# A change to a kernel

A Trainium2 kernel in raw Bass. Each change is traced through the code before it is run; then its result is given, and at the end why.

## The inputs

From the reference program:

~~~python
D_MODEL = 1024
BATCH = 1
SEQ = 2048
DEPTH = 1
CHUNK = 64
NORM_EPS = 1e-6
POOL_WIDTH = D_MODEL // 4
POOL_WINDOWS = (2, 4, 8, 16)
POOL_GROUPS = len(POOL_WINDOWS)
POOL_GROUP_DIM = POOL_WIDTH // POOL_GROUPS
ATTN_HEAD_DIM = 64
ATTN_HEADS = D_MODEL // 256
ATTN_V_DIM = 2 * ATTN_HEAD_DIM
ATTN_QK_WIDTH = ATTN_HEADS * 2 * ATTN_HEAD_DIM
ATTN_V_WIDTH = ATTN_HEADS * ATTN_V_DIM
ROPE_THETA = 10000.0
Q_BLOCK = 128
SSM_WIDTH = D_MODEL // 4
SSM_GROUP_DIM = 16
SSM_GROUPS = SSM_WIDTH // SSM_GROUP_DIM
SSM_STATE = 64
DT_MIN = 0.001
DT_MAX = 0.1
IN_WIDTH = POOL_WIDTH + 2 * ATTN_QK_WIDTH + ATTN_V_WIDTH + SSM_WIDTH
N_BRANCHES = 3
MOE_GROUPS = 4
EXPERTS_PER_GROUP = 8
N_EXPERTS = MOE_GROUPS * EXPERTS_PER_GROUP
TOP_K_EXPERT = 2
EXPERT_FF = 512
MOE_BLOCK = 128
kernel_name = "hybrid_chunk_causal_pool_diffattn_s5_hmoe"
~~~

The reference program's inputs, by name, type and shape:

~~~text
x: float32 [1, 2048, 1024]
c: float32 [1, 1024]
positions: int32 [1, 2048]
ada_w: float32 [1, 1024, 6144]
ada_b: float32 [1, 6144]
norm1_g: float32 [1, 1024]
w_in: float32 [1, 1024, 2048]
pool_w: float32 [1, 4, 64, 64]
pool_scale: float32 [1, 256]
q_norm_g: float32 [1, 64]
k_norm_g: float32 [1, 64]
lambda_q1: float32 [1, 64]
lambda_k1: float32 [1, 64]
lambda_q2: float32 [1, 64]
lambda_k2: float32 [1, 64]
subln_g: float32 [1, 128]
lam_re: float32 [1, 16, 64]
lam_im: float32 [1, 16, 64]
log_dt: float32 [1, 16]
b_re: float32 [1, 16, 64, 16]
b_im: float32 [1, 16, 64, 16]
c_re: float32 [1, 16, 16, 64]
c_im: float32 [1, 16, 16, 64]
d_skip: float32 [1, 256]
glu_w: float32 [1, 256, 256]
glu_b: float32 [1, 256]
proj_a: float32 [1, 256, 1024]
proj_b: float32 [1, 512, 1024]
proj_c: float32 [1, 256, 1024]
gate_w: float32 [1, 1024, 3072]
gate_b: float32 [1, 3072]
w_out: float32 [1, 1024, 1024]
norm2_g: float32 [1, 1024]
router_g_w: float32 [1, 1024, 4]
router_g_b: float32 [1, 4]
router_e_w: float32 [1, 1024, 32]
router_e_b: float32 [1, 32]
moe_w1: float32 [1, 32, 1024, 512]
moe_w3: float32 [1, 32, 1024, 512]
moe_w2: float32 [1, 32, 512, 1024]
~~~

## The kernel

This version passes the check below. Parts that the changes do not touch are left out, as marked.

~~~python
import math
from contextlib import ExitStack
import numpy as np
import concourse.bass as bass
from concourse import mybir
F32 = mybir.dt.float32
F32R = mybir.dt.float32r
I32 = mybir.dt.int32
U32 = mybir.dt.uint32
ALU = mybir.AluOpType
ACT = mybir.ActivationFunctionType
AX = mybir.AxisListType.X
P = 128
T = 2048
D = 1024
KD = D // P
# ... lines 17 to 19 left out
HEADS = 4
# ... lines 21 to 28 left out
IN_W = C0 + SSM_W
LAMBDA_INIT = 0.8 - 0.6 * math.exp(-0.3 * 0)
NEG = -1e30
GROUPS = 16
SL = 8
# ... lines 34 to 72 left out
        self.eng, self.sem, self.n = eng, sem, 0
# ... lines 74 to 78 left out
class Stage:
    def __init__(self, nc, name):
        self.nc, self.name, self.ctx, self.sems = nc, name, ExitStack(), []
# ... lines 82 to 85 left out
    def sb(self, name, shape, dt=F32):
        return self.ctx.enter_context(self.nc.sbuf_tensor(f"{self.name}_{name}", shape, dt))
    def ps(self, name, shape):
        return self.ctx.enter_context(self.nc.psum_tensor(f"{self.name}_{name}", shape, F32))
    def sem(self, name):
        s = self.ctx.enter_context(self.nc.semaphore(f"{self.name}_{name}"))
        self.sems.append(s)
        return s
# ... lines 94 to 104 left out
def whole_turns(nc, link, ang, tmp):
# ... lines 106 to 108 left out
    link(nc.vector.tensor_scalar(tmp, tmp, magic, None, ALU.subtract))
# ... lines 110 to 119 left out
def gate_plan():
    wanted = [7] * 4 + [5] * 4 + [3] * 8
    first, last = KD, 2 * KD
    slots, placed, owed = [], first, 0
    total = 12 * KD
    for i in range(NT):
        n = i // 4 + 2
        row = []
        for j in range(n):
            owed += wanted[i] / n
            room = KD - placed % KD
            take = min(int(owed + 1e-6), room, total - last - placed)
            if i == NT - 1 and j == n - 1:
                take = min(total - last - placed, room)
            row.append(take)
            placed += take
# ... lines 136 to 142 stand in the diff
    first_fill, slots = gate_plan()
    reached = [first_fill]
    for row in slots:
        reached.append(reached[-1] + sum(row))
    def units_by(i):
        return reached[i + 1] // KD
    pairs = [(i, c, min(512, (i + 1) * P - c * 512), c == i // 4) for i in range(NT) for c in range(i // 4 + 1)]
    first_pair = [next(n for n, u in enumerate(pairs) if u[0] == i) for i in range(NT)] + [len(pairs)]
    turn_units = [(i, c, min(4, i + 1 - 4 * c)) for i in range(NT) for c in range(i // 4 + 1)]
    NP = len(pairs)
    def turns_before(item):
        return item // NT * NP + first_pair[item % NT]
    def scored_in(step, ahead):
        return ahead[step:step + 2] if step % 2 == 0 else []
# ... lines 157 to 163 stand in the diff
        o = s.sb("o", [P, NT, P])
        osq = s.sb("osq", [P, P])
        zero = s.sb("zero", [P, P])
        raw, w_hi, w_lo = wt["raw"], wt["w_hi"], wt["w_lo"]
        gates = s.sb("gates", [P, 2, 512])
# ... lines 169 to 171 left out
        mx = s.sb("mx", [P, RING, 2, 4])
        nm = s.sb("nm", [P, RING, 2])
        den = s.sb("den", [P, RING, 2])
        rec = s.sb("rec", [P, RING, 2])
        ss = s.sb("ss", [P, NT])
# ... lines 177 to 183 stand in the diff
        with nc.Block() as block:
            @block.sync
            def _(sp):
                def load_v(h):
                    sp.dma_start(vT[:], g["zT"][h + V0 // P]).then_inc(q["v_ready"], 16)
                def load_qk(h, t):
                    at = slice(t * 512, (t + 1) * 512)
                    for to, frm, first in ((q_hi, "qk_hi", 0), (k_hi, "qk_hi", HEADS), (q_lo, "qk_lo", 0), (k_lo, "qk_lo", HEADS)):
                        sp.dma_start(to[:, at].bitcast(F32), g[frm][h + first, :, at]).then_inc(qk_ready[t], 16)
                def load_w(c):
                    at = c % (HEADS * CH) * P
# ... lines 195 to 203 left out
                load_v(0)
                for t in range(1, TB):
                    load_qk(0, t)
                for h in range(HEADS):
                    for u in range(NU):
                        if u == units_by(NT - 3):
                            sp.wait_ge(q["scored"], 2 * NP * (h + 1))
                            if h + 1 < HEADS:
                                for t in range(TB):
                                    load_qk(h + 1, t)
                            else:
                                sp.dma_start(late_hi[:].bitcast(F32), g["late_hi"][:, :, 0:512]).then_inc(q["late"], 16)
                                sp.dma_start(late_lo[:].bitcast(F32), g["late_lo"][:, :, 0:512]).then_inc(q["late"], 16)
                        if u == NU - 1:
                            y_hi, y_lo = S[:, (NT * h + NT - 1) % RING, 0, :], S[:, (NT * h + NT - 1) % RING, 1, :]
                            sp.wait_ge(q["o_split"], 4 * h + 4)
# ... lines 220 to 235 stand in the diff
                    i, c, width, _ = pairs[p]
                    gp = NP * h + p
                    if c == 0 and i % 4 == 0:
                        pe.wait_ge(qk_ready[i // 4], 64 * (h + 1))
                    if gp >= 2:
                        pe.wait_ge(q["evacuated"], 2 * gp - 2)
                    if h >= 1 and p in (2, 3):
                        pe.wait_ge(q["o_split"], 4 * h)
                    for a, b in ((q_hi, k_hi), (q_hi, k_lo), (q_lo, k_hi)):
                        for m in range(2):
                            own = slice(m * DH, (m + 1) * DH)
# ... lines 247 to 258 left out
                def weigh_v(h, n):
                    i, c, blocks = turn_units[n]
                    if c == 0 and NT * h + i >= 1:
                        pe.wait_ge(q["o_copied"], NT * h + i)
                        pe.wait_ge(q["o_squared"], NT * h + i)
# ... lines 264 to 267 left out
                    mm.then_inc(q["summed"], 1)
                def gate(gn):
                    gu, k = gn // KD, gn % KD
                    c, tb = gu // 2, gu % 2
                    b, at = c % 2, slice(tb * 512, (tb + 1) * 512)
# ... lines 273 to 276 left out
                    pe.matmul(bank[7][:], w_hi[b][:, k, :], h_hi[:, k, at], start=k == 0, stop=False)
                    pe.matmul(bank[7][:], w_hi[b][:, k, :], h_lo[:, k, at], start=False, stop=False)
                    mm = pe.matmul(bank[7][:], w_lo[b][:, k, :], h_hi[:, k, at], start=False, stop=k == KD - 1)
                    if k == KD - 1:
                        mm.then_inc(q["gate_summed"], 1)
                def turn_v(h):
                    pe.wait_ge(q["v_ready"], 16 * (h + 1))
                    for t in range(TB):
# ... lines 285 to 288 left out
                        for j in range(4):
                            mm = pe.transpose(bank[4 + t % 2][:, j * P:(j + 1) * P],
                                              vT[:, t * 512 + j * P:t * 512 + (j + 1) * P], const(g, "ident"))
                        mm.then_inc(q["v_turned"], 1)
                done = 0
                for h in range(HEADS):
# ... lines 295 to 329 left out
                    for c in range(4):
                        pe.wait_ge(q["o_normed"], 4 * h + c + 1)
                        for j in range(4):
                            mm = pe.transpose(bank[c][:, j * P:(j + 1) * P], o[:, 4 * c + j, :], const(g, "ident"))
                        mm.then_inc(q["o_turned"], 1)
# ... lines 335 to 338 left out
            def _(act):
# ... lines 340 to 351 left out
                def exps(item, m):
# ... lines 353 to 356 left out
                    nc.scalar.activation(S[:, at, m, :n], S[:, at, m, :n], ACT.Exp, bias=nm[:, at, m:m + 1],
                                         scale=g["q_scale"][:, item // NT, item % NT, m:m + 1], accum_out=den[:, at, m:m + 1]).then_inc(q["exped"], 1)
                def place(h, n):
                    act.wait_ge(q["a_turned"], NP * h + n + 1)
                    if NP * h + n >= 2:
                        act.wait_ge(q["summed"], NP * h + n - 1)
                    b = turn_units[n][2]
                    nc.scalar.copy(aT[:, n % 2, :b, :], bank[4 + n % 2][:, :b * P].rearrange("p (a b) -> p a b", b=P)).then_inc(q["a_placed"], 1)
                def take(item):
                    act.wait_ge(q["summed"], turns_before(item + 1))
                    frm, i, at = bank[6][:, 0:P], item % NT, item % RING
                    nc.scalar.activation(o[:, i, :], frm, ACT.Copy, scale=rec[:, at, 0:1]).then_inc(q["o_copied"], 1)
                    if item >= 1:
                        act.wait_ge(q["o_squared"], item)
                    nc.scalar.activation(osq[:], frm, ACT.Square, scale=rec[:, at, 0:1], accum_out=ss[:, i:i + 1]).then_inc(q["o_squared"], 1)
# ... lines 372 to 376 left out
                act.wait_ge(q["lam_ready"], 1)
                nc.scalar.activation(den[:, 2, :], den[:, 1, :], ACT.Exp).then_inc(q["lam"], 1)
                placed, done = 0, 0
                for h in range(HEADS):
# ... lines 381 to 410 left out
                    act.wait_ge(q["o_squared"], NT * (h + 1))
                    nc.scalar.activation(ss[:], ss[:], ACT.Sqrt, scale=1.0 / P, bias=eps[:]).then_inc(q["o_rooted"], 1)
# ... lines 413 to 419 left out
                    for c in range(4):
                        act.wait_ge(q["o_turned"], 4 * h + c + 1)
                        nc.scalar.activation(S[:, (NT * h + NT - 1) % RING, 0, c * 512:(c + 1) * 512].bitcast(F32R), bank[c][:], ACT.Copy,
                                             scale=gcol[:, 0:1]).then_inc(q["o_placed"], 1)
# ... lines 424 to 428 left out
            def _(dve):
                link = Chain(dve, q["dve_done"])
                def evacuate(h, p):
# ... lines 432 to 435 left out
                    if h >= 1 and p == first_pair[2]:
                        dve.wait_ge(q["y_stored"], 32 * h)
# ... lines 438 to 453 left out
                def scales(item):
                    at = item % RING
                    dve.wait_ge(q["exped"], 2 * item + 2)
                    if item >= RING:
                        dve.wait_ge(q["o_squared"], item - RING + 1)
# ... lines 459 to 470 left out
                def lower(c):
                    dve.wait_ge(q["w_high"], c)
                    nc.vector.tensor_tensor(w_lo[c % 2][:].rearrange("p k n -> p (k n)"), raw[:].rearrange("p k n -> p (k n)"),
                                            w_hi[c % 2][:].rearrange("p k n -> p (k n)").bitcast(F32), ALU.subtract).then_inc(q["w_split"], 1)
# ... lines 475 to 481 left out
                nc.vector.memset(none[:], 0.0).then_inc(q["lam_ready"], 1)
                dve.wait_ge(q["lam"], 1)
# ... lines 484 to 489 left out
                for h in range(HEADS):
# ... lines 491 to 511 left out
                    dve.wait_ge(q["o_rooted"], h + 1)
                    link(nc.vector.reciprocal(ss[:], ss[:]))
                    dve.wait_ge(q["o_copied"], NT * (h + 1))
                    for c in range(4):
                        nc.vector.tensor_tensor(o[:, 4 * c:4 * c + 4, :], o[:, 4 * c:4 * c + 4, :],
                                                ss[:, 4 * c:4 * c + 4].unsqueeze(2).broadcast_to([P, 4, P]), ALU.mult).then_inc(q["o_normed"], 1)
# ... lines 518 to 520 left out
                    for c in range(4):
                        at = slice(c * 512, (c + 1) * 512)
                        slot = (NT * h + NT - 1) % RING
                        dve.wait_ge(q["o_placed"], 4 * h + c + 1)
                        nc.vector.scalar_tensor_tensor(S[:, slot, 1, at].bitcast(F32R), bank[c][:], gcol[:, 0:1], S[:, slot, 0, at],
                                                       ALU.mult, ALU.subtract).then_inc(q["o_split"], 1)
        s.end()
def cols(nc, sp, to, row, n, sem):
    sp.dma_start(to, row.rearrange("a (k p) -> p (a k)", p=P), allow_slow_non_contiguous=True).then_inc(sem, 16)
# ... lines 530 to 534 left out
class GateFill:
    def __init__(self, nc, g, sems, tiles, h_hi, h_lo, c0, count, ring, last=False, crossed=False):
        self.nc, self.g, self.tiles, self.h_hi, self.h_lo = nc, g, tiles, h_hi, h_lo
        self.c0, self.count, self.ring, self.last = c0, count, ring, last
        self.bank = [sems.ps("gate_bank0", [P, 512]), sems.ps("gate_bank1", [P, 512])]
        self.raw_ready, self.w_high, self.w_split = sems.sem("raw_ready"), sems.sem("w_high"), sems.sem("w_split")
        self.summed, self.placed = sems.sem("gate_summed"), sems.sem("gate_placed")
# ... lines 542 to 548 left out
    def load(self, sp, j):
        src = self.g["gate_w"][0].rearrange("(k p) n -> p k n", p=P)
        sp.dma_start(self.tiles["raw"][:], src[:, :, bass.ds((self.c0 + j) * P, P)]).then_inc(self.raw_ready, 16)
# ... lines 552 to 556 left out
    def store(self, sp, u, load=True):
# ... lines 558 to 560 left out
        j, half = self.unit(u)
        at = slice(T // 2 + half * 512, T // 2 + half * 512 + 512)
        sp.dma_start(self.g["gateT"][bass.ds(self.c0 + j, 1), :, at].rearrange("a p n -> p (a n)"),
                     self.tiles["out"][:, u % 2, :]).then_inc(self.stored[u % 2], 16)
# ... lines 565 to 568 left out
    def higher(self, act, j):
# ... lines 570 to 574 left out
        if j >= 2:
            act.wait_ge(self.summed, 2 * (j - 1) + (1 if self.crossed and j == 2 else 0))
        self.nc.scalar.copy(self.tiles["w_hi"][b][:].rearrange("p k n -> p (k n)"),
                            self.tiles["raw"][:].rearrange("p k n -> p (k n)")).then_inc(self.w_high, 1)
    def lower(self, pool, j):
        pool.wait_ge(self.w_high, j + 1)
        b = (self.ring + j + 1) % 3
        self.nc.gpsimd.tensor_tensor(self.tiles["w_lo"][b][:].rearrange("p k n -> p (k n)"), self.tiles["raw"][:].rearrange("p k n -> p (k n)"),
                                     self.tiles["w_hi"][b][:].rearrange("p k n -> p (k n)").bitcast(F32), ALU.subtract).then_inc(self.w_split, 1)
    def out(self, act, u):
        act.wait_ge(self.summed, u + 1)
        if u >= 2:
            act.wait_ge(self.stored[u % 2], 16 * (u // 2))
        self.nc.scalar.activation(self.tiles["out"][:, u % 2, :], self.bank[u % 2][:], ACT.Identity,
                                  bias=self.tiles["gb"][:, self.c0 + self.unit(u)[0]:self.c0 + self.unit(u)[0] + 1]).then_inc(self.placed, 1)
        if u % 2 == 1 and u // 2 + 1 < self.count:
            self.higher(act, u // 2 + 1)
    def group(self, pe, n):
        u, k = n // KD, n % KD
        j, half = self.unit(u)
        high, low = self.h_hi[half], self.h_lo[half]
        b = (self.ring + j) % 3
        if k == 0 and j >= 1:
            pe.wait_ge(self.w_split, j)
        if k == 0 and u >= 2:
            pe.wait_ge(self.placed, u - 1)
        pe.matmul(self.bank[u % 2][:], self.tiles["w_hi"][b][:, k, :], high[:, k, :], start=k == 0, stop=False)
        pe.matmul(self.bank[u % 2][:], self.tiles["w_hi"][b][:, k, :], low[:, k, :], start=False, stop=False)
# ... lines 603 to 620 stand in the diff
        fill = GateFill(nc, g, s, tiles, h_hi, h_lo, 0, 3, 0, crossed=True)
# ... lines 622 to 636 stand in the diff
                fill.store(sp, 0, load=False)
                for u in range(1, 4):
                    fill.store(sp, u)
                for n in range(8):
                    c, tb = n // TB, n % TB
                    at = slice(tb * 512, (tb + 1) * 512)
                    if n == TB:
                        fill.store(sp, 4)
                    sp.wait_ge(y_split, n + 1)
                    sp.dma_start(g["y_hi"][:, c, at], ya_hi[:, c, at].bitcast(F32)).then_inc(y_stored, 16)
                    sp.dma_start(g["y_lo"][:, c, at], ya_lo[:, c, at].bitcast(F32)).then_inc(y_stored, 16)
                fill.store(sp, 5)
                sp.wait_ge(c_ready, 32)
                fill.wait_all(sp)
# ... lines 651 to 657 stand in the diff
            def _(pe):
                for n in range(8):
                    c, tb = n // TB, n % TB
                    if tb == 0:
                        for u in ((0, 1), (2, 3, 4))[c]:
                            if u == 2:
# ... lines 664 to 675 stand in the diff
            def _(act):
                fill.higher(act, 0)
                for n in range(8):
                    c, tb = n // TB, n % TB
# ... lines 680 to 687 stand in the diff
                    act.wait_ge(placed, n + 1)
                    nc.scalar.copy(ya_hi[:, c, at], ya[:, c, at]).then_inc(y_high, 1)
                fill.out(act, 5)
            @block.vector
            def _(dve):
                link = Chain(dve, dve_done)
                def wider(to, frm, by, at=slice(0, P)):
# ... lines 695 to 702 stand in the diff
                        wider(A[:], B[:], 4)
                        wider(B[:], A[:], 8, slice(64, P))
                    else:
# ... lines 706 to 717 stand in the diff
                    dve.wait_ge(y_high, n + 1)
                    nc.vector.tensor_tensor(ya_lo[:, c, at], ya[:, c, at], ya_hi[:, c, at].bitcast(F32), ALU.subtract).then_inc(y_split, 1)
        s.end()
def stage_ssm(nc, g, uc, ycT, last, ahead, tiles, h_hi, h_lo):
    GU = 4
    LEVELS = (SC - 1).bit_length()
    with Stage(nc, "ssm") as s:
# ... lines 725 to 729 left out
        lam = s.sb("lam", [GROUPS, 2, P])
# ... lines 731 to 733 left out
        pw = s.sb("pw", [P, 2, SL + 1, GROUPS])
# ... lines 735 to 753 left out
        bank = [s.ps(f"bank{i}", [P, 512]) for i in range(6)]
        names = ("small dve_done act_done exped exped2 wrapped sined turned placed c_turned ready "
                 "e_ready u_copied u_turned u_placed m_turned m_placed k_summed k_placed v_summed v_placed "
                 "rj_ready r_ready stepped scanned y_summed y_placed m2_ready y_turned skipped squared "
                 "gated gelued glued opened y_high y_split set_up").split()
        q = {n: s.sem(n) for n in names}
        y_stored = [s.sem("y_stored0"), s.sem("y_stored1")]
# ... lines 761 to 763 left out
        fill = GateFill(nc, g, s, tiles, h_hi, h_lo, 3, 21, 0, last=True)
        ahead.update({n: s.kept_sem(n) for n in ("raw_landed", "y_landed", "sg0_landed", "sg1_landed")})
        gateT = g["gateT"].rearrange("(b k) p n -> p k b n", b=3)
        with nc.Block() as block:
            @block.sync
            def _(sp):
                for j, n in enumerate(("lam_re", "lam_im")):
                    for r in range(2):
                        sp.dma_start(lam[:, j, r * 64:(r + 1) * 64], g[n][0]).then_inc(q["small"], 16)
                sp.dma_start(dt[:], g["log_dt"].broadcast_to([P, GROUPS])).then_inc(q["small"], 16)
                for to, names_ in ((q1, ("b_re", "b_im")), (q2, ("b_im", "b_re"))):
                    for r in range(2):
                        sp.dma_start(to[r * 64:(r + 1) * 64], g[names_[r]][0].rearrange("g p c -> p g c")).then_inc(q["small"], 16)
                for m, names_ in enumerate((("c_re", "c_im"), ("c_im", "c_re"))):
                    for r in range(2):
                        sp.dma_start(craw[:, m, :, r * 64:(r + 1) * 64],
                                     g[names_[r]][0].rearrange("(h g) c p -> (g c) h p", h=2)).then_inc(q["small"], 16)
                cols(nc, sp, dcol[:, 0, :], g["d_skip"], 2, q["small"])
                cols(nc, sp, dcol[:, 1, :], g["glu_b"], 2, q["small"])
                sp.dma_start(glu[:], g["glu_w"][0].rearrange("(k p) n -> p k n", p=P)).then_inc(q["small"], 16)
# ... lines 784 to 805 left out
                for n in range(8):
# ... lines 807 to 809 left out
                    sp.dma_start(g["y_hi"][:, 6 + c, at], yc_hi[:, n % 2, :].bitcast(F32)).then_inc(y_stored[n % 2], 16)
                    sp.dma_start(g["y_lo"][:, 6 + c, at], yc_lo[:, n % 2, :].bitcast(F32)).then_inc(y_stored[n % 2], 16)
                    if n in (4, 6):
                        fill.store(sp, 36 + n // 2)
                    if n == 4:
                        sp.wait_ge(y_stored[0], 32)
                        sp.wait_ge(y_stored[1], 32)
# ... lines 817 to 821 left out
                for b in range(2):
                    sp.wait_ge(y_stored[b], 128)
            @block.gpsimd
            def _(pool):
                for j in range(20):
                    fill.lower(pool, j)
            @block.tensor
            def _(pe):
# ... lines 830 to 841 left out
                pe.wait_ge(q["small"], 16 * 16)
# ... lines 843 to 932 left out
            def _(act):
# ... lines 934 to 946 left out
                act.wait_ge(q["small"], 16 * 16)
# ... lines 948 to 952 left out
                nc.scalar.activation(t[5][:], t[4][:], ACT.Sin, scale=-1.0, bias=half_pi[:]).then_inc(q["sined"], 1)
                for u in range(1, 8):
                    fill.out(act, u)
                for tn in range(TURNS):
# ... lines 957 to 967 left out
                    for lv in range(LEVELS):
                        if lv in (2, 4, 6):
                            fill.out(act, 8 + 6 * tn + lv // 2)
                        for gi in range(GU):
                            if LEVELS * tn + lv >= 2:
                                act.wait_ge(q["r_ready"], GU * (LEVELS * tn + lv - 2) + gi + 1)
                            nc.scalar.activation(RJ[:, lv % 2, gi, :], const(g, "swap"), ACT.Copy,
                                                 scale=apt[:, 1, lv, gi:gi + 1]).then_inc(q["rj_ready"], 1)
# ... lines 976 to 997 left out
                for n in range(8):
# ... lines 999 to 1001 left out
                    nc.scalar.activation(b, b, ACT.Sigmoid, scale=G2).then_inc(q["gated"], 1)
# ... lines 1003 to 1006 left out
                def high(n):
                    c, tb = n % 2, n // 2
                    act.wait_ge(q["ready"], n + 1)
                    if n >= 2:
                        act.wait_ge(y_stored[n % 2], 32 * (n // 2))
# ... lines 1012 to 1025 left out
            def _(dve):
# ... lines 1027 to 1154 left out
                def low(n):
                    c, tb = n % 2, n // 2
                    dve.wait_ge(q["y_high"], n + 1)
                    nc.vector.tensor_tensor(yc_lo[:, n % 2, :], ycT[:, c, tb * 512:(tb + 1) * 512], yc_hi[:, n % 2, :].bitcast(F32),
                                            ALU.subtract).then_inc(q["y_split"], 1)
# ... lines 1160 to 1174 left out
def stage_project(nc, g, rooms, h_hi, h_lo, wt):
# ... lines 1176 to 1190 left out
    XR, AR, W = 8, 7, 2 * D
    WARM, LAG = 3, 5
    early = [rooms[i // 4][:, i % 4 * W:(i % 4 + 1) * W] for i in range(AR + 1)]
    sums = early[AR]
# ... lines 1195 to 1200 left out
        c, tb = units[n]
# ... lines 1202 to 1212 left out
    with Stage(nc, "project") as s:
# ... lines 1214 to 1225 left out
        acc = [spare[:, 2 * T:2 * T + D], spare[:, 2 * T + D:3 * T]]
# ... lines 1227 to 1232 left out
        bank = [s.ps(f"bank{i}", [P, 512]) for i in range(8)]
# ... lines 1234 to 1245 left out
        with nc.Block() as block:
            @block.sync
            def _(sp):
# ... lines 1249 to 1262 left out
                def store_row(r):
                    sp.wait_ge(q["row_made"], r + 1)
                    sp.dma_start(g["rows"][r:r + 1, :], acc[r % 2][0:1, :]).then_inc(q["row_stored"], 16)
# ... lines 1266 to 1352 left out
            def _(pool):
                nc.gpsimd.memset(eps[:], EPS).then_inc(q["biased"], 1)
                nc.gpsimd.memset(half_pi[:], math.pi / 2).then_inc(q["biased"], 1)
                nc.gpsimd.memset(one[:], 1.0).then_inc(f["seeded"], 1)
                for i in range(NT):
                    if not on_dve(i):
                        pool.wait_ge(f["reduced"], i + 1)
                        nc.gpsimd.tensor_scalar(x[:, i % XR, :], x[:, i % XR, :], ss[:, i:i + 1], None, ALU.mult).then_inc(f["scaled_pool"], 1)
                pool.wait_ge(q["small"], 16 * 13)
                for j in (0, 2):
                    nc.gpsimd.tensor_scalar(gcol[:, j:j + 1], gcol[:, j:j + 1], DH ** -0.5, None, ALU.mult).then_inc(q["biased"], 1)
                def low(n):
                    m = order[n]
                    pool.wait_ge(q["q_high"], m + 1)
                    nc.gpsimd.tensor_tensor(o_lo[:, m % 2, :].bitcast(F32R), o[:, m % 2, :], o_hi[:, m % 2, :], ALU.subtract).then_inc(q["q_split"], 1)
                for n in range(NU):
                    if not is_z[n]:
                        low(n)
# ... lines 1371 to 1456 left out
            def _(act):
# ... lines 1458 to 1477 left out
                def split(c):
                    if c == 1:
                        act.wait_ge(f["w1_ready"], 16)
                    else:
                        act.wait_ge(q["raw_ready"], 16 * max(1, c))
                    if c >= 2:
                        act.wait_ge(q["summed"], chunk_end(c - 2))
                    nc.scalar.copy(w_hi[c % 2][:].rearrange("p k n -> p (k n)"), raw_of(c).rearrange("p k n -> p (k n)")).then_inc(q["w_high"], 1)
# ... lines 1486 to 1563 left out
            def _(dve):
                link = Chain(dve, q["dve_done"])
                ccol = g["ccol"]
                def split(c):
                    dve.wait_ge(q["w_high"], c + 1)
                    nc.vector.tensor_tensor(w_lo[c % 2][:].rearrange("p k n -> p (k n)"), raw_of(c).rearrange("p k n -> p (k n)"),
                                            w_hi[c % 2][:].rearrange("p k n -> p (k n)").bitcast(F32), ALU.subtract).then_inc(q["w_split"], 1)
# ... lines 1571 to 1577 left out
                def scale(i):
# ... lines 1579 to 1701 left out
def stage_merge_out(nc, g, ahead, lg, r):
# ... lines 1703 to 1711 left out
    with Stage(nc, "out") as s:
# ... lines 1713 to 1732 left out
        bank = [s.ps(f"bank{i}", [P, 512]) for i in range(8)]
# ... lines 1734 to 1787 left out
        with nc.Block() as block:
# ... lines 1789 to 1994 left out
            def _(dve):
# ... lines 1996 to 2018 left out
                    nc.vector.tensor_tensor(to, gate[1], gate[2], ALU.add).then_inc(q["mixed"], 1)
# ... lines 2020 to 2040 left out
                def scale(i):
# ... lines 2042 to 2074 left out
                def route_choice(c):
# ... lines 2076 to 2080 left out
                    tt(r["sm"][:, own], top[:, :, 1], top[:, :, 0], ALU.subtract).then_inc(q["diffed"], 1)
# ... lines 2082 to 2102 left out
            def _(pool):
                first_done(pool)
                nc.gpsimd.memset(wr[:], 0.0).then_inc(q["zeroed"], 1)
                pool.wait_ge(q["rows_ready"], 48)
                for i in range(NT):
                    pool.wait_ge(q["scaled"], i + 1)
                    nc.gpsimd.tensor_tensor(h2[:, i % 2, :], h2[:, i % 2, :], rows[1][:], ALU.add).then_inc(q["shifted"], 1)
        s.end()
def stage_moe(nc, g, r, lg):
# ... lines 2112 to 2120 left out
    with Stage(nc, "moe") as s:
# ... lines 2122 to 2148 left out
        O, M, before = r["hot"], r["picked"], r["before"]
# ... lines 2150 to 2177 left out
        def raw_2(at, k, first=0, n=PW):
            return W[:, bass.ds(at + (W2_AT + k * PW + first), n)]
        def slot(p, first=False):
            return p % R if first else (p + P13) % R
        with nc.Block() as block:
            @block.sync
            def _(sp):
# ... lines 2185 to 2209 left out
                sp.dma_start(row[:], g["rows"][3:4, :].broadcast_to([P, D])).then_inc(q["row_ready"], 16)
# ... lines 2211 to 2318 left out
            def _(act):
# ... lines 2320 to 2333 left out
                def place_x(b):
                    act.wait_ge(q["x_turned"], b + 1)
                    for half in range(2):
                        nc.scalar.copy(xT_hi[:, half * 4:half * 4 + 4, :], xb[half][:].rearrange("p (a n) -> p a n", n=P)).then_inc(q["x_high"], 1)
# ... lines 2338 to 2359 left out
                def turn(b, last=False, final=False):
# ... lines 2361 to 2364 left out
                    if last:
                        act.wait_ge(q["acc_done"], 1)
                        for n in range(4):
                            rows = slice(n * (T // 4), (n + 1) * (T // 4))
                            act.dma_start(g["out"][0][rows, :].rearrange("(p a) n -> p (a n)", p=P),
                                          g["acc"][rows, :].rearrange("(p a) n -> p (a n)", p=P)).then_inc(q["out_stored"], 16)
# ... lines 2371 to 2387 left out
            def _(dve):
                def low_13(b, at, ps, first=False):
                    for p in ps:
                        dve.wait_ge(q["w13_high"], b * P13 + (p + 1))
                        own = slot(p, first)
                        nc.vector.tensor_tensor(w_lo[:, own, :], raw(at, p), w_hi[:, own, :].bitcast(F32), ALU.subtract).then_inc(q["w1_low" if p < 4 else "w3_low"], 1)
                def low_2(b, e, k):
                    dve.wait_ge(q["w2_high"], b * P2 + (k + 1))
                    own = slot(P13 + k)
                    nc.vector.tensor_tensor(w_lo[:, own, :], raw_2(place_2(e), k), w_hi[:, own, :].bitcast(F32), ALU.subtract).then_inc(q["w2_low"], 1)
                def split_x(b):
                    for half in range(2):
                        dve.wait_ge(q["x_high"], b * 2 + (half + 1))
                        part = slice(half * 4, half * 4 + 4)
                        nc.vector.tensor_tensor(xT_lo[:, part, :], xb[half][:].rearrange("p (a n) -> p a n", n=P),
                                                xT_hi[:, part, :].bitcast(F32), ALU.subtract).then_inc(q["x_split"], 1)
# ... lines 2404 to 2410 left out
                def split_h(b):
                    dve.wait_ge(q["h_high"], b * 2 + 2)
                    nc.vector.tensor_tensor(hT_lo[:].rearrange("p k n -> p (k n)"), htb[:, :KS * P],
                                            hT_hi[:].rearrange("p k n -> p (k n)").bitcast(F32), ALU.subtract).then_inc(q["h_split"], 1)
# ... lines 2415 to 2487 left out
                ts(r["blk"][0:1, 288:289], ends[0:1, NE - 1:NE], float(LAST), None, ALU.subtract).then_inc(q["blk_made"], 1)
# ... lines 2489 to 2551 left out
            def _(pool):
# ... lines 2553 to 2560 left out
                def add_rows(b):
# ... lines 2562 to 2566 left out
                    pool.indirect_dma_start(out=g["acc"], out_offset=bass.IndirectOffsetOnAxis(ap=to_row[:, 0:1], axis=0), in_=y[:],
# ... lines 2568 to 2608 left out
INPUTS = ("x c positions ada_w ada_b norm1_g w_in pool_w pool_scale q_norm_g k_norm_g lambda_q1 lambda_k1 lambda_q2 lambda_k2 "
          "subln_g lam_re lam_im log_dt b_re b_im c_re c_im d_skip glu_w glu_b proj_a proj_b proj_c gate_w gate_b w_out norm2_g "
          "router_g_w router_g_b router_e_w router_e_b moe_w1 moe_w3 moe_w2").split()
def program(nc, g):
    g["rows"] = nc.dram_tensor("rows", (4, D), F32, kind="Internal").ap()
    for n in ("y_hi", "y_lo", "mix_hi", "mix_lo"):
        g[n] = nc.dram_tensor(n, (P, KD, T), F32, kind="Internal").ap()
    g["zT"] = nc.dram_tensor("zT", (IN_W // P, P, T), F32, kind="Internal").ap()
    for n in ("qk_hi", "qk_lo"):
        g[n] = nc.dram_tensor(n, (2 * HEADS, P, T), F32, kind="Internal").ap()
    for n in ("late_hi", "late_lo"):
        g[n] = nc.dram_tensor(n, (P, KD, T // 2), F32, kind="Internal").ap()
    g["gateT"] = nc.dram_tensor("gateT", (3 * KD, P, T), F32, kind="Internal").ap()
    g["h2"] = nc.dram_tensor("h2", (T, D), F32, kind="Internal").ap()
    g["acc"] = nc.dram_tensor("acc", (T + P, D), F32, kind="Internal").ap()
    with ExitStack() as keep:
        def sb(name, shape, dt=F32, ctx=keep):
            return ctx.enter_context(nc.sbuf_tensor(name, shape, dt))
        consts_room = ExitStack()
# ... lines 2628 to 2634 stand in the diff
        late_hi, late_lo = shared[:, 0], shared[:, 1]
        with ExitStack() as halves:
            h_hi = [sb("h_hi0", [P, KD, T // 2], F32R, halves),
                    shared[:].rearrange("p a k n -> p (a k n)").rearrange("p (k n) -> p k n", k=KD)]
# ... lines 2639 to 2657 stand in the diff
            with ExitStack() as room:
                ahead = {"raw": sb("out_raw", [P, 8, 512], F32, room), "y_hi": sb("out_y_hi0", [P, KD, 512], F32R, room),
# ... lines 2660 to 2665 stand in the diff
        consts_room.close()
def moe_part(nc, g, ahead, sb):
    r = {"wt": sb("wt", [P, 2, NT]), "dest": sb("dest", [P, 2, NT], U32), "blk": sb("blk", [1, 289], I32), "rb": sb("rb", [P, 36]),
         "eg": sb("eg", [P, NT, 4]), "sm": sb("sm", [P, NT])}
    with nc.sbuf_tensor("routes", [P, 4096], F32) as routes:
# ... lines 2671 to 2673 left out
    spent = CONSTS["half"][0]
# ... lines 2675 to 2677 left out
def kernel(**inputs):
# ... lines 2679 to 2690 left out
    g["out"] = nc.dram_tensor("out", (1, T, D), F32, kind="ExternalOutput").ap()
# ... lines 2692 to 2694 left out
~~~

## The check

Each version is built for the chip and then run in the instruction-level simulator with its race detector on. The run must end, and the outputs must be finite and agree with the reference within bounds. A version can fail by a data race, a semaphore race, a deadlock, NaN or inf, wrong values, a read of memory that it has not written, or a refusal by the build. The simulator fills memory that was never written with NaN and refuses most reads of bytes that still belong to an earlier tile. The race detector takes semaphore waits and drains, with what follows from them, as order. Queue order serves between TensorE's matmuls and transposes, except in the row-tile case below; on another engine it does not order a compute instruction's write after an earlier compute instruction's read, whatever the distance. It also counts as data races, when nothing orders them, two engines on one PSUM bank and 32-partition quadrant, reads included; two matmuls from different row tiles of one tiling mode into one bank and quadrant; and two Pool instructions in which different Q7 cores both read or both write the same 16 partitions, the cores being counted from each operand's start partition. A wait on an engine's compute instruction covers its earlier compute instructions. Most reads of SBUF or PSUM bytes last written under another tensor's name are refused, padding included.

## Change 1, to the kernel above

~~~diff
--- before.py
+++ after.py
@@ -136,7 +136,7 @@
             owed -= take
         slots.append(row)
     return first, slots
-def stage_attention(nc, g, h_hi, h_lo, late_hi, late_lo, wt):
+def stage_attention(nc, g, h_hi, h_lo, late_hi, late_lo, wt, pool_in):
     RING = 3
     CH, NU = 6, 12
     gate_w = g["gate_w"][0].rearrange("(k p) n -> p k n", p=P)
@@ -157,7 +157,8 @@
     with Stage(nc, "att") as s:
         flat = late_hi[:].rearrange("p k n -> p (k n)"), late_lo[:].rearrange("p k n -> p (k n)")
         q_hi, q_lo, k_hi, k_lo = flat[0][:, 0:T], flat[0][:, T:2 * T], flat[1][:, 0:T], flat[1][:, T:2 * T]
-        vT = s.sb("vT", [P, T])
+        s.sb("vT_room", [P, T])
+        vT = pool_in["u0"]
         val = s.sb("val", [P, NT, P])
         S = s.sb("S", [P, RING, 2, T])
         aT = s.sb("aT", [P, 2, 4, P])
@@ -177,7 +178,7 @@
         bank = [s.ps(f"bank{i}", [P, 512]) for i in range(8)]
         names = ("dve_done v_ready raw_ready w_high w_split gate_summed gate_placed "
                  "v_turned v_placed scored evacuated maxed exped scaled weighed a_turned a_placed "
-                 "summed o_copied o_squared o_rooted o_normed o_turned o_placed o_split y_stored lam_ready lam cleared late").split()
+                 "summed o_copied o_squared o_rooted o_normed o_turned o_placed o_split y_stored lam_ready lam cleared late pool_zeroed pool_ready u0_ready").split()
         q = {n: s.sem(n) for n in names}
         gate_stored = [s.sem("gate_stored0"), s.sem("gate_stored1")]
         qk_ready = [s.sem(f"qk_ready{i}") for i in range(TB)]
@@ -220,16 +221,30 @@
                             sp.dma_start(g["y_hi"][:, h + 2, :], y_hi).then_inc(q["y_stored"], 16)
                             sp.dma_start(g["y_lo"][:, h + 2, :], y_lo).then_inc(q["y_stored"], 16)
                         store_gates(NU * h + u)
-                        if u == 1 and h + 1 < HEADS:
+                        if h == 1 and u == 5:
+                            sp.wait_ge(q["pool_zeroed"], 1)
+                            for gr in range(4):
+                                at = slice((gr % 2) * 64, (gr % 2) * 64 + 64)
+                                sp.dma_start(pool_in["w"][at, gr // 2, at], g["pool_w"][0, gr]).then_inc(q["pool_ready"], 16)
+                            cols(nc, sp, pool_in["scale"][:], g["pool_scale"], 2, q["pool_ready"])
+                        if u == 1:
                             sp.wait_ge(q["v_turned"], TB * (h + 1))
-                            load_v(h + 1)
+                            if h + 1 < HEADS:
+                                load_v(h + 1)
+                            else:
+                                sp.dma_start(vT[:], g["zT"][0]).then_inc(q["u0_ready"], 16)
+                                sp.dma_start(g["acc"][T:T + P, :].rearrange("p (a n) -> p a n", n=P), zero[:].unsqueeze(1).broadcast_to([P, KD, P])).then_inc(q["cleared"], 16)
                 sp.wait_ge(q["raw_ready"], 16 * HEADS * CH)
-                sp.dma_start(g["acc"][T:T + P, :].rearrange("p (a n) -> p a n", n=P), zero[:].unsqueeze(1).broadcast_to([P, KD, P])).then_inc(q["cleared"], 16)
                 sp.wait_ge(q["cleared"], 16)
+                sp.wait_ge(q["u0_ready"], 16)
+                sp.wait_ge(q["pool_ready"], 16 * 5)
                 sp.wait_ge(q["late"], 32)
                 for b in range(2):
                     sp.wait_ge(gate_stored[b], 16 * HEADS * CH)
                 sp.wait_ge(q["y_stored"], 32 * HEADS)
+            @block.gpsimd
+            def _(pool):
+                nc.gpsimd.memset(pool_in["w"][:], 0.0).then_inc(q["pool_zeroed"], 1)
             @block.tensor
             def _(pe):
                 def score(h, p):
@@ -603,18 +618,17 @@
         mm = pe.matmul(self.bank[u % 2][:], self.tiles["w_lo"][b][:, k, :], high[:, k, :], start=False, stop=k == KD - 1)
         if k == KD - 1:
             mm.then_inc(self.summed, 1)
-def stage_pool(nc, g, uc, tiles, h_hi, h_lo):
+def stage_pool(nc, g, uc, tiles, h_hi, h_lo, pool_in):
     with Stage(nc, "pooling") as s:
+        first = s.sb("first", [P, 2, 512])
+        s.sb("u0_room", [P, T])
         ya = s.sb("ya", [P, 2, T])
         ya_hi, ya_lo = s.sb("ya_hi", [P, 2, T], F32R), s.sb("ya_lo", [P, 2, T], F32R)
-        ua = s.sb("ua", [P, 2, T])
+        ua = [pool_in["u0"], s.sb("u1", [P, T])]
         A, B = s.sb("A", [P, T]), s.sb("B", [P, T])
-        pw = s.sb("pw", [P, 2, P])
-        ps_col = s.sb("ps_col", [P, 2])
-        first = s.sb("first", [P, 2, 16])
+        pw, ps_col = pool_in["w"], pool_in["scale"]
         bank = [s.ps(f"bank{i}", [P, 512]) for i in range(6)]
-        u_ready = [s.sem("u_ready0"), s.sem("u_ready1")]
-        small, zeroed, c_ready = s.sem("small"), s.sem("zeroed"), s.sem("c_ready")
+        u1_ready, c_ready = s.sem("u1_ready"), s.sem("c_ready")
         dve_done, pooled, mixed, placed = s.sem("dve_done"), s.sem("pooled"), s.sem("mixed"), s.sem("placed")
         y_high, y_split, y_stored = s.sem("y_high"), s.sem("y_split"), s.sem("y_stored")
         h_ready = s.sem("h_ready")
@@ -622,15 +636,9 @@
         with nc.Block() as block:
             @block.sync
             def _(sp):
-                sp.dma_start(ua[:, 0, :], g["zT"][0]).then_inc(u_ready[0], 16)
+                sp.dma_start(ua[1][:], g["zT"][1]).then_inc(u1_ready, 16)
                 sp.dma_start(h_hi[1][:].bitcast(F32), g["late_hi"][:, :, 512:1024]).then_inc(h_ready, 16)
                 sp.dma_start(h_lo[1][:].bitcast(F32), g["late_lo"][:, :, 512:1024]).then_inc(h_ready, 16)
-                cols(nc, sp, ps_col[:], g["pool_scale"], 2, small)
-                sp.wait_ge(zeroed, 1)
-                for gr in range(4):
-                    at = slice((gr % 2) * 64, (gr % 2) * 64 + 64)
-                    sp.dma_start(pw[at, gr // 2, at], g["pool_w"][0, gr]).then_inc(small, 16)
-                sp.dma_start(ua[:, 1, :], g["zT"][1]).then_inc(u_ready[1], 16)
                 fill.load_next(sp, 0)
                 for c in range(2):
                     sp.dma_start(uc[:, c, :], g["zT"][C0 // P + c]).then_inc(c_ready, 16)
@@ -651,7 +659,6 @@
                 sp.wait_ge(y_stored, 256)
             @block.gpsimd
             def _(pool):
-                nc.gpsimd.memset(pw[:], 0.0).then_inc(zeroed, 1)
                 for j in range(3):
                     fill.lower(pool, j)
             @block.tensor
@@ -664,12 +671,10 @@
                                 pe.wait_ge(h_ready, 32)
                             for k in range(KD):
                                 fill.group(pe, u * KD + k)
-                    if n == 0:
-                        pe.wait_ge(small, 16 * 5)
                     pe.wait_ge(pooled, c + 1)
                     if n >= 2:
                         pe.wait_ge(placed, n - 1)
-                    pe.matmul(bank[n % 2][:], pw[:, c, :], ua[:, c, tb * 512:(tb + 1) * 512], start=True, stop=True).then_inc(mixed, 1)
+                    pe.matmul(bank[n % 2][:], pw[:, c, :], ua[c][:, tb * 512:(tb + 1) * 512], start=True, stop=True).then_inc(mixed, 1)
                 for k in range(KD):
                     fill.group(pe, 5 * KD + k)
             @block.scalar
@@ -680,8 +685,6 @@
                     if tb == 0:
                         for u in ((0, 1), (2, 3, 4))[c]:
                             fill.out(act, u)
-                    if n == 0:
-                        act.wait_ge(small, 16 * 5)
                     act.wait_ge(mixed, n + 1)
                     at = slice(tb * 512, (tb + 1) * 512)
                     nc.scalar.activation(ya[:, c, at], bank[n % 2][:], ACT.Copy, scale=ps_col[:, c:c + 1]).then_inc(placed, 1)
@@ -695,8 +698,9 @@
                     link(nc.vector.tensor_copy(to[at, 0:by], frm[at, 0:by]))
                     link(nc.vector.tensor_tensor(to[at, by:], frm[at, by:], frm[at, :T - by], ALU.add))
                 for c in range(2):
-                    dve.wait_ge(u_ready[c], 16)
-                    u = ua[:, c, :]
+                    if c == 1:
+                        dve.wait_ge(u1_ready, 16)
+                    u = ua[c][:]
                     wider(A[:], u, 1)
                     if c == 1:
                         wider(B[:], A[:], 2)
@@ -706,12 +710,12 @@
                         wider(B[:], A[:], 2, slice(64, P))
                     for half, sums in ((slice(0, 64), A), (slice(64, P), B)):
                         cnt = const(g, "cnt")[half, c * 16:(c + 1) * 16]
-                        link(nc.vector.tensor_tensor(first[half, c, :], sums[half, 0:16], cnt, ALU.mult))
-                        link(nc.vector.tensor_tensor(first[half, c, :], first[half, c, :], u[half, 0:16], ALU.subtract))
+                        link(nc.vector.tensor_tensor(first[half, c, 0:16], sums[half, 0:16], cnt, ALU.mult))
+                        link(nc.vector.tensor_tensor(first[half, c, 0:16], first[half, c, 0:16], u[half, 0:16], ALU.subtract))
                         link(nc.vector.scalar_tensor_tensor(u[half, :], sums[half, :], const(g, "width")[half, c:c + 1], u[half, :],
                                                             ALU.mult, ALU.subtract))
-                        link(nc.vector.tensor_copy(u[half, 0:16], first[half, c, :]))
-                    nc.vector.tensor_copy(first[:, c, :], u[:, 0:16]).then_inc(pooled, 1)
+                        link(nc.vector.tensor_copy(u[half, 0:16], first[half, c, 0:16]))
+                    nc.vector.tensor_copy(first[:, c, 0:16], u[:, 0:16]).then_inc(pooled, 1)
                 for n in range(8):
                     c, tb = n // TB, n % TB
                     at = slice(tb * 512, (tb + 1) * 512)
@@ -2628,7 +2632,7 @@
         g["consts"] = consts_room.enter_context(nc.sbuf_tensor("consts", [P, CONST_W], F32, side="right"))
         g["ccol"] = sb("ccol", [P, KD])
         g["gate_bias"], g["att_gcol"] = sb("gate_bias", [P, 3 * KD]), sb("att_gcol", [P, 2])
-        shared_room, weight_room = ExitStack(), ExitStack()
+        shared_room, weight_room, pool_room = ExitStack(), ExitStack(), ExitStack()
         with nc.sbuf_tensor("early0", [P, KD * D], F32) as early0:
             pass
         shared = sb("shared", [P, 2, KD, 512], F32R, shared_room)
@@ -2639,19 +2643,24 @@
             h_lo = sb("h_lo0", [P, KD, T // 2], F32R, halves)
             with nc.sbuf_tensor("early1", [P, KD * D], F32) as early1:
                 pass
+            with nc.sbuf_tensor("pool_u0", [P, T], F32) as u0:
+                pass
             with nc.sbuf_tensor("h_lo1", [P, KD, T // 2], F32R) as h_lo1:
                 weight_room.enter_context(nc.sbuf_tensor("right_line", [P, 88], F32, side="right"))
                 g["q_scale"] = weight_room.enter_context(nc.sbuf_tensor("q_scale", [P, HEADS, NT, 2], F32, side="right"))
                 g["att_lq"] = weight_room.enter_context(nc.sbuf_tensor("att_lq", [P, 4, DH], F32, side="right"))
                 wt = weight_tiles(lambda name, shape, dt=F32: weight_room.enter_context(nc.sbuf_tensor(name, shape, dt, side="right")))
                 stage_project(nc, g, [early0, early1], h_hi, [h_lo, h_lo1], wt)
-            stage_attention(nc, g, h_hi[0], h_lo, late_hi, late_lo, wt)
+            pool_in = {"u0": u0,
+                       "w": pool_room.enter_context(nc.sbuf_tensor("pool_w_in", [P, 2, P], F32, side="right")),
+                       "scale": pool_room.enter_context(nc.sbuf_tensor("pool_scale_in", [P, 2], F32, side="right"))}
+            stage_attention(nc, g, h_hi[0], h_lo, late_hi, late_lo, wt, pool_in)
         with ExitStack() as mixers:
             h_hi = [late_hi, sb("late1_hi", [P, KD, 512], F32R, mixers)]
             h_lo = [late_lo, sb("late1_lo", [P, KD, 512], F32R, mixers)]
             uc = sb("uc", [P, 2, T], ctx=mixers)
             tiles = gate_tiles(sb, mixers, wt, g["gate_bias"])
-            stage_pool(nc, g, uc, tiles, h_hi, h_lo)
+            stage_pool(nc, g, uc, tiles, h_hi, h_lo, pool_in)
             ycT = sb("ycT", [P, 2, T], ctx=mixers)
             last = {"yc_hi": sb("yc_hi", [P, 2, 512], F32R, mixers), "yc_lo": sb("yc_lo", [P, 2, 512], F32R, mixers),
                     "dcol": sb("dcol", [P, 2, 2], ctx=mixers), "glu": sb("glu", [P, 2, 256], ctx=mixers)}
@@ -2660,6 +2669,7 @@
                          "y_lo": sb("out_y_lo0", [P, KD, 512], F32R, room),
                          "sg0": sb("out_sg0", [P, 3, 512], F32, room), "sg1": sb("out_sg1", [P, 3, 512], F32, room)}
             stage_ssm(nc, g, uc, ycT, last, ahead, tiles, h_hi, h_lo)
+        pool_room.close()
         weight_room.close()
         shared_room.close()
         moe_part(nc, g, ahead, sb)
~~~

### Trace

1. The hunks in order.
 - `stage_attention` gains `pool_in`. `vT` becomes `pool_in["u0"]`, and an unused `vT_room` [P, T] keeps the old space.
 - Three semaphores are added: `pool_zeroed`, `pool_ready`, `u0_ready`.
 - SP: at h=1, u=5 it loads `pool_in["w"]` (4 blocks) and `scale`. At u=1 the wait on `v_turned` now runs for every head. On the last head it loads zT[0] into `vT` and clears the `acc` tail. Two end waits are added.
 - A gpsimd block in attention does one memset.
 - `stage_pool`: `first` is now [P, 2, 512] and placed first, then `u0_room` [P, T]. `ua` becomes a list of u0 and a new `u1`. `pw` and `ps_col` come from `pool_in`. `u_ready`, `small` and `zeroed` go, with their waits and loads, except that the zT[1] load and its wait stay, now on `u1_ready`.
 - DVE slices change to `first[half, c, 0:16]`.
 - `program`: `u0` is allocated and freed between early1 and h_lo1. `pool_w_in` and `pool_scale_in` are added on the right side, and `pool_room` closes after ssm.

2. Where does `u0` lie? `with nc.sbuf_tensor("pool_u0", ...) as u0: pass` comes after `halves` has taken h_hi[0] and h_lo, and after early1 was freed. So its address is the left top after h_lo0, the same start as early1 and h_lo1. Left top L = base + shared (32 KiB) + h_hi0 (8·1024·4 = 32 KiB) + h_lo0 (32 KiB). u0 covers [L, L+8 KiB). In attention, `vT_room` has the stage's first printed `s.sb` and the left top is again L, because h_lo1 closed with its `with`. So `vT_room` lies exactly on u0: both are [P, T] F32, 8 KiB. The `Stage` lines left out (82 to 85) could hold an allocation. The lines before the Stage allocate nothing in the printed part.

3. Does u0 stay clear in stage_pool? `halves` closes after attention, so the left top returns to base + 32 KiB, just past shared. Then come late1_hi [P, 8, 512] = 16 KiB, late1_lo 16 KiB, uc [P, 2, T] = 16 KiB, and `gate_tiles` (left out). L is 64 KiB above the start of these, and 48 KiB are used by the three.
 `first` is 2·512·4 = 4 KiB, and `u0_room` follows it. For `u0_room` to fall on u0, `gate_tiles` must take 64 − 48 − 4 = 12 KiB on the left. What does it hold? The names used are raw, w_hi (3 slots by `% 3`), w_lo (3), out [P, 2, 512], gb. `wt` supplies raw, two w_hi, two w_lo. One more w_hi and one more w_lo of KD·128·4 = 4 KiB each make 8 KiB, and `out` [P, 2, 512] is 4 KiB. That is 12 KiB, with gb = `g["gate_bias"]`. So `first` was widened to 4 KiB precisely to land `u0_room` on L. The sum fits exactly, with `gate_tiles` unseen. The `gates` of attention are a stage tensor, so `out` is indeed new.

4. Are reads of u0 refused as bytes last written under another name? In attention `vT` is first written by `load_v(0)`, under pool_u0. Earlier writes in project under h_lo1 or early1 are overwritten by a DMA of all [P, T]. Later `load_v` calls and the zT[0] load write the same name. `vT_room` and `u0_room` are never written. Stage_pool reads u0 with no other writer between: `uc`, late1 and gate tiles lie below. That closes by the DMA covering the whole tile.

5. Can the load of zT[0] overtake the PE's transposes of vT? At h=3, u=1 SP waits `v_turned` ≥ TB·4 = 16. `turn_v` increments once per t, after the last transpose of t, so 16 means every transpose of head 3 has completed. Does the PE reach `turn_v(3)` without SP passing u=1? For heads 0 to 2 the same wait stood at the same place for the same count form, TB·(h+1). For h=3 the PE needs v_ready 64, issued at h=2, u=1. At u=1 SP has just done `store_gates(NU*h+1)`, whose gates may precede or follow turn_v. The heads' schedule repeats, so the wait for head 3 is the pattern of heads 0 to 2. The later SP work, `u == units_by(NT-3)`, follows. What the PE may need from SP before turn_v(3) is k/q chunks and v, issued in head 2, and weights from lines left out, also periodic. Last-head weight loads are not more. No cycle appears.

6. The `acc` clear moved from the end to u=1. It reads `zero`, [P, P]. Who writes it? The lines are left out (475 to 481 region). Previously SP waited only on `raw_ready` 16·24 before the DMA, which says raw loads are done; ordering against the memset of `zero` came from indirect waits. Now at h=3 SP has waited `v_turned` ≥ 16, gate stores and `q["scored"]` ≥ 2·NP·(h+1) for head 2, and y stores whose `o_split` increments come from DVE. `o_split` ≥ 12, waited in head 2 at u = NU−1, covers earlier DVE instructions. A memset on DVE before the head loop is covered. If `zero` is a Pool memset it would sit in a gpsimd block, but the new hunk adds the only printed block of gpsimd in attention. `zero` on ACT would likewise be covered: `gate_stored`-linked placements are ACT's. Later, is `zero` rewritten? No printed line does so. The `acc` tail is not otherwise written before moe.

7. Pool inputs. The memset of `pool_in["w"]` on Pool increments `pool_zeroed` to 1 once. SP waits 1 at h=1, u=5, then makes 4 block DMAs plus `cols`: 5·16 = 80. The end wait is 16·5 = 80. Each gr: partitions (gr%2)·64 on, column block likewise, index gr//2; disjoint, and all inside [P, 2, P]. `cols` targets [P, 2], as before. Memset before DMA is ordered by the semaphore.
 Is the address freshly free? `pool_w_in` is placed on the right after the `wt` tensors, 1 KiB plus 8 B. Project may have used that region, but project's `Stage` ends with `s.end()`, taken as a barrier. `u == 5` falls in `range(12)`, so it is reached.

8. The right-side order: opened consts, then `weight_room`, then `pool_room`; closed pool, weight, ..., consts. That is stack order. On the left `mixers` closes first, then `shared_room`. `u0`'s handle is used after its `with` has ended, as `early0` is used by `stage_project`, so a stale handle is accepted. The right growth costs 1 KiB in attention, pool and ssm. Attention's own left sum is unchanged. Ssm's total cannot be formed. In stage_pool the old ua (16), pw (1), small items become first 4, u0_room 8, u1 8: growth near 4 KiB. Printed sums there: ya 16, ya_hi 16, ya_lo 16, first 4, u0_room 8, u1 8, A 8, B 8 = 84 KiB, over 92 KiB on the left, and consts and wt (about 20 KiB) on the right; roughly 200 KiB, dependent on consts, is left open but consts is not printed.

9. Removed waits in stage_pool. PE's `small` 80 and ACT's `small` 80 are replaced by SP's end wait on `pool_ready` 80 and `s.end()`. For c=0 DVE has no wait; `u0_ready` ≥ 16 on SP before the stage end covers it. For c=1 `u1_ready` 16. DVE writes u and PE reads after `pooled` c+1: the final `tensor_copy` to `first[:, c, 0:16]` reads u[:, 0:16], after linked writes. `u1` is written whole by zT[1]. Does u1's fresh space race? Attention has ended.
 `ua[1][:]` on an sbuf tensor and `ua[c][:, ...]` are 2-D, matching shapes. `u[half, :]` on an AP is fine. `cnt` is [64, 16] against `first[half, c, 0:16]`, equal.
 `first` and u1 start partitions match their operands, as before.

10. The riskiest access is stage_pool's use of the freed `u0` under whatever lies at L. It is closed by the 48 + 12 + 4 KiB sum, where 12 KiB rests on `gate_tiles`. The second is the early `zero` read, closed by SP's `o_split` wait of head 2. The space margin stays partly open. The forecast is a pass.

Verdict before the run: it passes the check (chance of passing: 77 in 100).

### Result

The version passed the check. It also gave the right result on a Trainium2 chip.

## Why change 1 passed

A near version failed with a semaphore race:

~~~text
SemaphoreRace: SP (I-4285) increments semaphore 203:att_pool_ready from 80 to 96 and is not ordered after Pool (I-11470)'s wait for it >= 80, which can be met by Pool (I-4334) (incremented it to 16), Pool (I-4335) (incremented it to 32), Pool (I-4336) (incremented it to 48), Pool (I-4337) (incremented it to 64), Pool (I-4338) (incremented it to 80) and also by Pool (I-4335) (incremented it to 32), Pool (I-4336) (incremented it to 48), Pool (I-4337) (incremented it to 64), Pool (I-4338) (incremented it to 80) and this update: on hardware the wait may pass after either.
~~~

From that version to this one:

~~~diff
--- before.py
+++ after.py
@@ -179,5 +179,5 @@
         names = ("dve_done v_ready raw_ready w_high w_split gate_summed gate_placed "
                  "v_turned v_placed scored evacuated maxed exped scaled weighed a_turned a_placed "
-                 "summed o_copied o_squared o_rooted o_normed o_turned o_placed o_split y_stored lam_ready lam cleared late pool_zeroed pool_ready").split()
+                 "summed o_copied o_squared o_rooted o_normed o_turned o_placed o_split y_stored lam_ready lam cleared late pool_zeroed pool_ready u0_ready").split()
         q = {n: s.sem(n) for n in names}
         gate_stored = [s.sem("gate_stored0"), s.sem("gate_stored1")]
@@ -222,4 +222,10 @@
                             sp.dma_start(g["y_lo"][:, h + 2, :], y_lo).then_inc(q["y_stored"], 16)
                         store_gates(NU * h + u)
+                        if h == 1 and u == 5:
+                            sp.wait_ge(q["pool_zeroed"], 1)
+                            for gr in range(4):
+                                at = slice((gr % 2) * 64, (gr % 2) * 64 + 64)
+                                sp.dma_start(pool_in["w"][at, gr // 2, at], g["pool_w"][0, gr]).then_inc(q["pool_ready"], 16)
+                            cols(nc, sp, pool_in["scale"][:], g["pool_scale"], 2, q["pool_ready"])
                         if u == 1:
                             sp.wait_ge(q["v_turned"], TB * (h + 1))
@@ -227,9 +233,10 @@
                                 load_v(h + 1)
                             else:
-                                sp.dma_start(vT[:], g["zT"][0]).then_inc(q["pool_ready"], 16)
+                                sp.dma_start(vT[:], g["zT"][0]).then_inc(q["u0_ready"], 16)
                                 sp.dma_start(g["acc"][T:T + P, :].rearrange("p (a n) -> p a n", n=P), zero[:].unsqueeze(1).broadcast_to([P, KD, P])).then_inc(q["cleared"], 16)
                 sp.wait_ge(q["raw_ready"], 16 * HEADS * CH)
                 sp.wait_ge(q["cleared"], 16)
-                sp.wait_ge(q["pool_ready"], 16 * 6)
+                sp.wait_ge(q["u0_ready"], 16)
+                sp.wait_ge(q["pool_ready"], 16 * 5)
                 sp.wait_ge(q["late"], 32)
                 for b in range(2):
@@ -239,9 +246,4 @@
             def _(pool):
                 nc.gpsimd.memset(pool_in["w"][:], 0.0).then_inc(q["pool_zeroed"], 1)
-                pool.wait_ge(q["pool_zeroed"], 1)
-                for gr in range(4):
-                    at = slice((gr % 2) * 64, (gr % 2) * 64 + 64)
-                    pool.dma_start(pool_in["w"][at, gr // 2, at], g["pool_w"][0, gr]).then_inc(q["pool_ready"], 16)
-                cols(nc, pool, pool_in["scale"][:], g["pool_scale"], 2, q["pool_ready"])
             @block.tensor
             def _(pe):
~~~

The easiest thing to break was the bookkeeping for data loaded one stage ahead. `pool_ready` now has one issuer and five DMAs: four `pool_w` blocks and one `cols` load. SP's `sp.wait_ge(q["pool_ready"], 16 * 5)` asks for their whole sum, 80. The load of `zT` into `vT` counts alone on `u0_ready`. No foreign increment can fill either wait, so the tiles have landed when SP passes both.

In the near version Pool issued the five DMAs and SP added the `zT` load to the same `pool_ready`. Pool's wait for 80 (I-11470) could be met by I-4334 to I-4338, or by four of those plus SP's I-4285, the `zT` load, which is the only printed SP DMA on that semaphore. The printed SP wait, `16 * 6`, needed all six and is not the one named. The rule is the message's: no unordered increment may be able to stand in for one that a wait counts. The Trainium skill's DMA page warns likewise of two in-flight DMAs on one semaphore.

The other risk is `u0` living in freed space. `vT_room` and `u0_room` are never written and keep its bytes free. `first`, widened to 4 KiB, brings `u0_room` to that address if the unprinted `gate_tiles` takes 12 KiB.

The trace in hindsight. The forecast was right. Step 7 decided the semaphore part with 5 times 16 equal to 80, all from SP, but it did not ask what a sixth DMA on `pool_ready` would do; step 9 names `u0_ready` only as cover for the read.

Step 6 is false in "Previously SP waited only on `raw_ready`": SP had also waited `o_split` at 4, 8, 12 and 16 by then. Step 8 miscounts the growth of `stage_pool`: by its own items about 17 KiB become 20, which is near 3 KiB, and 4 KiB is reached only with the 1 KiB that moved to the right side.

Step 3 rests on the left-out `gate_tiles`, step 6 on the left-out writer of `zero`, and step 7 on the left-out `s.end()`. The pass settles, for this build and in the simulator, the placement of `u0`, the early read of `zero` and the space sum left open in step 8. The correct result on the chip is a separate run.

To carry over. When loads are moved ahead into another stage, list for each semaphore every DMA and issuing engine that increments it, and check that no wait for part of the sum can be met by a DMA that is not ordered after that wait, as one from another queue may be.
